# A change to a kernel

A Trainium2 kernel in Tile. Each change is traced through the code before it is run; then its result is given, and at the end why.

## The inputs

From the reference program:

~~~python
D_MODEL = 1024
BATCH = 1
SEQ = 128
DEPTH = 1
DEC_BATCH = 1
DEC_SEQ = 1024
PAST_LEN = 128
GRID_W = 64
MIX_WIDTH = D_MODEL
POOL_WIDTH = MIX_WIDTH // 2
LRU_WIDTH = MIX_WIDTH - POOL_WIDTH
IN_WIDTH = POOL_WIDTH + 2 * LRU_WIDTH
POOL_WINDOWS = (2, 4, 8, 16)
POOL_GROUPS = len(POOL_WINDOWS)
POOL_GROUP_DIM = POOL_WIDTH // POOL_GROUPS
LRU_HEADS = 8
LRU_HEAD_DIM = LRU_WIDTH // LRU_HEADS
CONV_WIDTH = 4
CONV_LEFT = 2
LRU_C = 8.0
N_DIRS = 2
D_FF = ((8 * D_MODEL + 3 * 256 - 1) // (3 * 256)) * 256
N_MOD = 6
NORM_EPS = 1e-6
kernel_name = 'hymba_pool_rglru_prefix_dit_step'
_drawn_inputs = setup_inputs
def setup_inputs(seed: int = 0) -> dict:
    key = jax.random.key(seed)
    ks = jax.random.split(key, 24)
    f32 = jnp.float32
    nrm = lambda k, shape, s: jax.random.normal(k, shape, f32) * s
    a0 = jax.random.uniform(ks[20], (DEPTH, N_DIRS, LRU_WIDTH), f32, minval=0.9, maxval=0.999)
    s0 = a0 ** (1.0 / LRU_C)
    lam = jnp.log(s0) - jnp.log1p(-s0)
    return {
        'x_prompt': nrm(ks[0], (BATCH, SEQ, D_MODEL), 1.0),
        'x_sample': nrm(ks[1], (DEC_BATCH, DEC_SEQ, D_MODEL), 1.0),
        'c': nrm(ks[2], (DEC_BATCH, D_MODEL), 1.0),
        'state_lru': nrm(ks[3], (DEC_BATCH, DEPTH, N_DIRS, LRU_WIDTH), 0.5),
        'c_ctx': nrm(ks[4], (D_MODEL,), 1.0),
        'w_mod': nrm(ks[5], (DEPTH, D_MODEL, N_MOD * D_MODEL), D_MODEL ** -0.5),
        'b_mod': nrm(ks[6], (DEPTH, N_MOD * D_MODEL), 0.01),
        'norm_mix_pre': 1.0 + nrm(ks[7], (DEPTH, D_MODEL), 0.05),
        'norm_mix_post': 1.0 + nrm(ks[8], (DEPTH, D_MODEL), 0.05),
        'norm_ffn_pre': 1.0 + nrm(ks[9], (DEPTH, D_MODEL), 0.05),
        'norm_ffn_post': 1.0 + nrm(ks[10], (DEPTH, D_MODEL), 0.05),
        'w_in': nrm(ks[11], (DEPTH, D_MODEL, IN_WIDTH), D_MODEL ** -0.5),
        'w_pool': nrm(ks[12], (DEPTH, POOL_GROUPS, POOL_GROUP_DIM, POOL_GROUP_DIM), POOL_GROUP_DIM ** -0.5),
        'pool_scale': 1.0 + nrm(ks[13], (DEPTH, POOL_WIDTH), 0.1),
        'conv_w': nrm(ks[14], (DEPTH, CONV_WIDTH, LRU_WIDTH), CONV_WIDTH ** -0.5),
        'conv_b': nrm(ks[15], (DEPTH, LRU_WIDTH), 0.01),
        'lru_w_a': nrm(ks[16], (DEPTH, N_DIRS, LRU_HEADS, LRU_HEAD_DIM, LRU_HEAD_DIM), LRU_HEAD_DIM ** -0.5),
        'lru_b_a': nrm(ks[17], (DEPTH, N_DIRS, LRU_WIDTH), 0.01),
        'lru_w_x': nrm(ks[18], (DEPTH, N_DIRS, LRU_HEADS, LRU_HEAD_DIM, LRU_HEAD_DIM), LRU_HEAD_DIM ** -0.5),
        'lru_b_x': nrm(ks[19], (DEPTH, N_DIRS, LRU_WIDTH), 0.01),
        'lru_lambda': lam,
        'w_out': nrm(ks[21], (DEPTH, MIX_WIDTH, D_MODEL), MIX_WIDTH ** -0.5),
        'w_ffn_in': nrm(ks[22], (DEPTH, D_MODEL, 2 * D_FF), D_MODEL ** -0.5),
        'w_ffn_out': nrm(ks[23], (DEPTH, D_FF, D_MODEL), D_FF ** -0.5),
    }
def setup_inputs(seed=0):
    import zlib
    import numpy as np
    out = dict(_drawn_inputs(seed))
    spreads = {}
    factors = {'state_lru': 3.714,
     'b_mod': 3.214,
     'pool_scale': 2.99,
     'conv_b': 3.501,
     'lru_b_a': 45.719,
     'lru_b_x': 8.0}
    for name, (base, spread) in spreads.items():
        noise = np.random.default_rng([zlib.crc32(name.encode()), seed]).standard_normal(out[name].shape)
        drawn = base * np.exp(spread * noise) if base else spread * noise
        out[name] = __import__('jax').numpy.asarray(drawn.astype(out[name].dtype))
    for name, factor in factors.items():
        out[name] = (out[name] * factor).astype(out[name].dtype)
    return out
~~~

## The kernel

This version passes the check below. Parts that the changes do not touch are left out, as marked.

~~~python
from contextlib import ExitStack
import concourse.bass as bass
import concourse.tile as tile
from concourse import mybir
from concourse._compat import with_exitstack
F32 = mybir.dt.float32
F32R = mybir.dt.float32r
I32 = mybir.dt.int32
AF = mybir.ActivationFunctionType
OP = mybir.AluOpType
D = 1024
KT = 8
SEQ = 128
T = 1152
NT = 9
TG = 384
NG = 3
FF = 22
LT = 4
GRID = 64
WINDOWS = (2, 4, 8, 16)
EPS = 1e-6
NSLOT = 19
PITCH = 80
PADW = 152 + 16 * PITCH
VEC = {}
_o = 0
for _n, _w in (("bm1", 16), ("bm2", 16), ("g1", 8), ("g2", 8), ("cw", 16), ("cb", 4), ("ps", 4),
               ("lam", 8), ("ba", 8), ("bx", 8), ("st", 8), ("edge", 64)):
    VEC[_n] = (_o, _w)
    _o += _w
NVEC = _o
SEM = 0.15
DMA_RATE = 360e3
# ... lines 35 to 40 stand in the diff
        self.tile = None
        self.users = 0
        self.seq = None
    @property
# ... lines 45 to 48 left out
    def all(self):
        return [(self, i) for i in range(self.n)]
# ... lines 51 to 54 left out
class Sched:
    def __init__(self, counts):
        self.ops = []
        self.counts = counts
# ... lines 59 to 63 left out
    def op(self, engs, fn, r=(), w=(), tset=None, prio=None, lat=0.0):
        o = Op()
        o.idx = len(self.ops)
        o.engs = engs
        o.tag = self.tag
        o.fn = fn
        o.tset = tset
        o.prio = o.idx + self.shift if prio is None else prio
        o.lat = lat
        deps = set()
        bufs = []
        for k in r:
            if k in self.lastw:
                deps.add(self.lastw[k])
        for k in w:
            if k in self.lastw:
                deps.add(self.lastw[k])
            deps.update(self.lastr.get(k, ()))
        for k in r:
            self.lastr.setdefault(k, []).append(o)
        for k in w:
            self.lastw[k] = o
            self.lastr[k] = []
        for k in list(r) + list(w):
            if isinstance(k[0], Buf) and k[0] not in bufs:
                bufs.append(k[0])
                k[0].users += 1
        o.deps = deps - {o}
        o.bufs = bufs
        o.start = o.end = None
        self.ops.append(o)
        return o
    def run(self):
        order = {}
# ... lines 98 to 102 left out
        nxt = {t: 0 for t in order}
        free = {t: [0.0] * self.counts[t] for t in order}
        left = {}
        bend = {}
        engs = {}
# ... lines 108 to 115 left out
        for o in self.ops:
            nd[o] = len(o.deps)
            for d in o.deps:
                succ.setdefault(d, []).append(o)
# ... lines 120 to 122 left out
        for b in {b for o in self.ops for b in o.bufs}:
            left[b] = b.users
        alive = set()
        cur_set = None
        dma_free = 0.0
        out = []
        n = len(self.ops)
# ... lines 130 to 136 stand in the diff
                    for d in o.deps:
                        x = d.end + lat_of(d.eng, e)
                        if x > t:
                            t = x
                    ok = True
# ... lines 142 to 175 stand in the diff
                cur_set = o.tset[0]
            o.eng = e
            o.start = t
            if e == "SP":
                s = max(t + 0.6, dma_free)
                dma_free = s + dur
                engs[e] = t + 0.1
                o.end = dma_free + DMA_LAT - 0.6
            else:
                o.end = t + dur
                engs[e] = o.end
            o.end += o.lat
# ... lines 188 to 194 stand in the diff
                left[b] -= 1
                if not left[b]:
                    free[b.tag].append(bend[b] + SEM)
                    free[b.tag].sort()
            for e2, _ in o.engs:
                cand[e2].remove(o)
            for s in succ.get(o, ()):
                nd[s] -= 1
                if not nd[s]:
                    enq(s)
            out.append(o)
        return out
def lat_of(a, b):
# ... lines 208 to 216 stand in the diff
    return (("ACT", cp(n, ps) + 0.093 * ptr),)
def c_dve(n, fast=False, ptr=0):
    return (("DVE", 0.068 + n * (0.52 if fast else 1.042) / 1000 + 0.067 * ptr),)
def c_any(n, ps=False):
    return c_act(n, ps) + c_dve(n, not ps)
SIG, EXP, SQ, GEL, SIL, TANH = ("sig",), ("exp",), ("sqrt",), ("gelu",), ("silu",), ("sig", "exp", "gelu", "silu")
@with_exitstack
def kernel_body(ctx: ExitStack, tc: tile.TileContext, x, cT, vec, rows, w_modA, w_modB, w_in, w_gate,
                      w_pool, w_out, w_fi, w_fo, y, st_out):
    nc = tc.nc
    const = ctx.enter_context(tc.tile_pool(name="const", bufs=1))
    sp = ctx.enter_context(tc.tile_pool(name="slots", bufs=1))
# ... lines 229 to 240 stand in the diff
        def fn(e):
            k = {a: (b() if callable(b) else b) for a, b in kw.items()}
            nc.scalar.activation(dst(), src(), func, **k)
        return S.op(c_act(n, ps, ptr), fn, r, w, tset)
    def anycopy(dst, src, w, r, n, ps=False, engs=None):
        def fn(e):
            if e == "ACT":
                nc.scalar.activation(dst(), src(), AF.Copy)
            else:
                nc.vector.tensor_copy(dst(), src())
        return S.op(engs or c_any(n, ps), fn, r, w)
# ... lines 252 to 259 left out
    def dve(fn, w, r, n, fast=False, ptr=0):
        return S.op(c_dve(n, fast, ptr), lambda e: fn(), r, w)
    def tt(dst, a, b, w, r, n, op=OP.mult):
        return dve(lambda: nc.vector.tensor_tensor(dst(), a(), b(), op=op), w, r, n)
# ... lines 264 to 267 left out
    def pool(fn, w, r, dur):
        return S.op((("POOL", dur),), lambda e: fn(), r, w)
# ... lines 270 to 272 left out
    class Unit:
        def __init__(self, src, tag="ring"):
            raw = sb("raw", "raw", (128, 1024))
            dma(lambda: raw.t, lambda: src, raw.all(), [], 524288)
            self.h = h = sb("uh", tag, (128, 1024), F32R)
            self.l = l = sb("ul", tag, (128, 1024), F32R)
            split(lambda: raw.t, lambda: h.t, lambda: l.t, h.all(), l.all(), raw.all(), 1024)
    def rsqrt_mean(ss):
        r = tiny("r")
        a = sb("a", "tiny", (128, 2), n=2)
        act(lambda: a.t[:, 0:1], lambda: ss.t[:, 0:1], [a[0]], ss.all(), AF.Sqrt, 1, tset=SQ, scale=1.0 / D,
            bias=epsc)
        dve(lambda: nc.vector.tensor_scalar(a.t[:, 1:2], ss.t[:, 0:1], -0.5 / D, -0.5 * EPS, op0=OP.mult, op1=OP.add),
            [a[1]], ss.all(), 1)
        def fn():
            nc.vector.reciprocal(r.t[:, 0:1], a.t[:, 0:1])
            nc.vector.scalar_tensor_tensor(r.t[:, 1:2], r.t[:, 0:1], a.t[:, 1:2], r.t[:, 0:1],
                                           op0=OP.mult, op1=OP.mult)
            nc.vector.scalar_tensor_tensor(r.t[:, 0:1], r.t[:, 1:2], 1.5, r.t[:, 0:1], op0=OP.add, op1=OP.mult)
        S.op((("DVE", 0.6),), lambda e: fn(), a.all(), r.all())
# ... lines 293 to 298 stand in the diff
    LO = const.tile([128, KT, T], F32R, name="LO")
    sT = const.tile([128, KT, 2, 16], F32, name="sT")
    s1 = const.tile([128, KT, 2], F32, name="s1")
    b1 = const.tile([128, KT, 2], F32, name="b1")
    s2 = const.tile([128, KT, 2], F32, name="s2")
    b2 = const.tile([128, KT, 2], F32, name="b2")
    sm = const.tile([128, 8, 6], F32, name="sm")
    stT = const.tile([128, 2, LT], F32, name="stT")
    gdram = dram.tile([2, 2, D], F32, name="gdram")
    x1d = dram.tile([T, D], F32, name="x1d")
# ... lines 309 to 312 left out
    def V(name):
        o, w = VEC[name]
        return vt[:, o:o + w]
    VK = [("vt",)]
    dma(lambda: cv, lambda: cT, [("cv",)], [], 8192)
# ... lines 318 to 323 stand in the diff
        tset=SIL)
    xs = {}
    def load_x(t):
        xt = sb("xt", shape=(128, D))
        dma(lambda: xt.t, lambda: x[t * 128:(t + 1) * 128], xt.all(), [], 524288)
        return xt
    def load_modA(q):
        ts = []
        for i in range(4):
            w = sb("wm", "f", (128, 2, 2, 256))
            dma(lambda w=w, i=i: w.t, lambda i=i: w_modA[q, :, 2 * i:2 * i + 2], w.all(), [], 524288)
# ... lines 335 to 341 stand in the diff
        r = rsqrt_mean(ss)
        dve(lambda: nc.vector.tensor_scalar(xn.t, xt.t, r.t[:, 0:1], None, op0=OP.mult), xn.all(),
            xt.all() + r.all(), 1024, True, 1)
        for g in range(2):
            pt = bank("pt")
            def tr(g=g, pt=pt):
                for i in range(4):
                    k = 4 * g + i
                    nc.tensor.transpose(pt.t[:, i * 128:(i + 1) * 128], xn.t[:, k * 128:(k + 1) * 128], ident)
            pe(tr, pt.all(), xn.all() + [("id",)], 0.43)
# ... lines 352 to 357 stand in the diff
                for i in range(4):
                    d, p = stage[4 * g + i].t[:, t * 128:(t + 1) * 128], pt.t[:, i * 128:(i + 1) * 128]
                    if e == "ACT":
                        nc.scalar.activation(d, p, AF.Copy)
                    else:
                        nc.vector.tensor_copy(d, p)
# ... lines 364 to 369 stand in the diff
                for kt in (2 * i, 2 * i + 1):
                    for j in range(4):
                        kind, kk = divmod(j, 2)
                        nc.tensor.matmul(pm.t[32 * j:32 * j + 32, 0:128], sT[:, kt].rearrange("p a b -> p (a b)"),
                                         ws[i].t[:, kt % 2, kind, kk * 128:(kk + 1) * 128],
                                         start=kt == 0, stop=kt == KT - 1)
            pe(fn, pm.all(), ws[i].all() + [("sT",)], 0.33)
        mr = sb("mr", "mr", (128, 256))
        anycopy(lambda: mr.t[:, 0:128], lambda: pm.t[:, 0:128], mr.all(), pm.all(), 128, True)
        pt = bank("pt")
        pe(lambda: nc.tensor.transpose(pt.t[:, 0:128], mr.t[:, 0:128], ident), pt.all(), mr.all() + [("id",)], 0.2)
        o, _ = VEC["bm1"]
        ks = slice(2 * q, 2 * q + 2)
        def fin():
            pv = pt.t[:, 0:128].rearrange("p (a b v r) -> p a b v r", a=2, b=2, v=2)[:, :, :, :, 0]
            bm = vt[:, o:o + 16].rearrange("p (a k) -> p a k", a=2)[:, :, ks]
            nc.vector.tensor_tensor(s1[:, ks], pv[:, 1], bm[:, 1, :, None].to_broadcast([128, 2, 2]), op=OP.add)
            g = V("g1")[:, ks]
            nc.vector.scalar_tensor_tensor(s1[:, ks], s1[:, ks], 1.0, g[:, :, None].to_broadcast([128, 2, 2]),
                                           op0=OP.add, op1=OP.mult)
# ... lines 390 to 395 stand in the diff
            dve(lambda a=a, b=b, v=v: nc.vector.tensor_scalar(
                stage[k].t[:, a:b], stage[k].t[:, a:b], s1[:, k, v:v + 1], b1[:, k, v:v + 1],
                op0=OP.mult, op1=OP.add), sk, [("mod1", k // 2)], b - a, True, 2)
        c = slice(tg * TG, (tg + 1) * TG)
        split(lambda: stage[k].t[:, c], lambda: HT[:, k, c], lambda: LO[:, k, c], K("H", [k], TT(tg)),
              K("L", [k], TT(tg)), sk, TG)
# ... lines 402 to 407 stand in the diff
                wh = u.h.t[:, k * 128:(k + 1) * 128]
                wl = u.l.t[:, k * 128:(k + 1) * 128]
                for i, (w, src) in enumerate(((wh, HT), (wh, LO), (wl, HT))):
                    for tg in tgs:
                        mm(ps[tg].t[:, :TG], w, src[:, k, tg * TG:(tg + 1) * TG],
                           k == 0 and i == 0, k == KT - 1 and i == 2)
            pe(fn, [b for tg in tgs for b in ps[tg].all()], u.h.all() + u.l.all() + K("H", [k], ts) + K("L", [k], ts),
               0.48 * len(tgs))
    us = {}
    def evac_x(j, tg, p):
# ... lines 418 to 428 left out
        else:
            anycopy(lambda: u.t[:, 5 + tg * TG:5 + (tg + 1) * TG], lambda: p.t[:, :TG], [u[tg]], p.all(), TG, True)
    mix = {}
    def evac(m, tg, p):
        if m < 4:
            evac_x(m, tg, p)
        else:
# ... lines 436 to 443 stand in the diff
    wu = {m: None for m in range(12)}
    wu[0] = Unit(w_in[0])
    for t in range(3):
        stage_x(t)
# ... lines 448 to 454 stand in the diff
            for m in M0[1:]:
                wu[m] = Unit(w_in[m])
            for t in range(3, 6):
                xs[t] = load_x(t)
        if q < 3:
            wmq.append(load_modA(q + 1))
# ... lines 461 to 463 left out
        for tg in range(2):
# ... lines 465 to 471 left out
        for tg in range(2):
# ... lines 473 to 478 left out
        pend[m][2] = bank()
        gemm_in(wu[m], pend[m], range(KT), (2,))
        evac(m, 2, pend[m][2])
    ls, e_, z_, zz, q_, ncl = (sm[:, :, i] for i in range(6))
    cl = ls
# ... lines 484 to 491 left out
    def lsig2():
        nc.gpsimd.tensor_tensor(z_, z_, e_, op=OP.mult)
        nc.gpsimd.tensor_tensor(zz, z_, z_, op=OP.mult)
        nc.gpsimd.tensor_scalar(q_, zz, 1.0 / 17, 1.0 / 15, op0=OP.mult, op1=OP.add)
        for n in (13, 11, 9, 7, 5, 3, 1):
            nc.gpsimd.tensor_tensor(q_, q_, zz, op=OP.mult)
            nc.gpsimd.tensor_scalar(q_, q_, 1.0 / n, None, op0=OP.add)
        nc.gpsimd.tensor_tensor(q_, q_, z_, op=OP.mult)
        nc.gpsimd.tensor_scalar(q_, q_, 2.0, None, op0=OP.mult)
        nc.gpsimd.tensor_tensor(ls, ls, q_, op=OP.subtract)
    pool(lsig2, [("ls",)], [("e",), ("z",), ("zz",)], 5.0)
    def lsig3():
        nc.vector.tensor_scalar(ncl, ls, -8.0, 0.0, op0=OP.mult, op1=OP.max)
        nc.vector.tensor_scalar(cl, ncl, -1.0, None, op0=OP.mult)
# ... lines 506 to 511 stand in the diff
        for (a, b), o in zip(SEG, (0, 3)):
            act(lambda a=a, b=b, o=o: xb.t[:, a:b], lambda a=a, b=b, o=o: u.t[:, o + a + 2:o + b + 2], xb.all(),
                u.all() + VK, AF.Identity, b - a, ptr=2, bias=V("cb")[:, j:j + 1], scale=cw[:, 2:3])
            for k in (0, 1, 3):
                dve(lambda a=a, b=b, o=o, k=k: nc.vector.scalar_tensor_tensor(
                    xb.t[:, a:b], u.t[:, o + a + k:o + b + k], cw[:, k:k + 1], xb.t[:, a:b],
                    op0=OP.mult, op1=OP.add), xb.all(), u.all(), b - a, ptr=1)
        xh = sb("xh", dt=F32R)
        xl = sb("xl", dt=F32R)
        split(lambda: xb.t, lambda: xh.t, lambda: xl.t, xh.all(), xl.all(), xb.all(), T)
        raw = sb("graw", "raw", (128, 1024))
        dma(lambda: raw.t[:, :512], lambda: w_gate[j], raw.all(), [], 262144)
# ... lines 524 to 530 stand in the diff
                wc = slice((2 * d + ax) * 128, (2 * d + ax + 1) * 128)
                o = sb("ri", n=3)
                (it if ax else rt)[d] = o
                bias = V("bx" if ax else "ba")[:, d * 4 + j:d * 4 + j + 1]
                for tg in range(NG):
                    c = slice(tg * TG, (tg + 1) * TG)
                    p = bank("pt")
                    def g(c=c, p=p, wc=wc):
                        mm(p.t[:, :TG], gh.t[:, wc], xh.t[:, c], True, False)
                        mm(p.t[:, :TG], gh.t[:, wc], xl.t[:, c], False, False)
                        mm(p.t[:, :TG], gl.t[:, wc], xh.t[:, c], False, True)
# ... lines 542 to 589 stand in the diff
        raw = sb("praw", "raw", (128, 1024))
        dma(lambda: raw.t[:, :512], lambda: w_pool, raw.all(), [], 262144)
        ph = sb("ph", "gw", (128, 512), F32R)
        pl = sb("pl", "gw", (128, 512), F32R)
        split(lambda: raw.t[:, :512], lambda: ph.t, lambda: pl.t, ph.all(), pl.all(), raw.all(), 512)
        pw["h"], pw["l"] = ph, pl
# ... lines 596 to 601 stand in the diff
            nc.gpsimd.memset(X.t[:, 0:8], 0.0)
            nc.gpsimd.memset(X.t[:, 136:152], 0.0)
            nc.gpsimd.memset(X.t[:, 152:].rearrange("p (r c) -> p r c", c=PITCH)[:, :, GRID:], 0.0)
        pool(z, [X[3]], [], 0.4)
        def ev(m, tg, p):
            if tg == 0:
                copy2(((lambda: X.t[:, 8:136], lambda: p.t[:, 0:128]),
                       (lambda: rows_of(X.t, 0, 4), lambda: p.t[:, 128:384].rearrange("p (r c) -> p r c", c=GRID))),
                      [X[0]], p.all())
            else:
# ... lines 612 to 626 stand in the diff
        mix[g] = mx
        def edges():
            el, er = vt[:, e0:e0 + hw], vt[:, e0 + 8:e0 + 8 + hw - 1]
            nc.vector.tensor_tensor(W.t[:, 8:8 + hw], W.t[:, 8:8 + hw], el, op=OP.mult)
            wl = rows_of(W.t, 0, 16)
            nc.vector.tensor_tensor(wl[:, :, 0:hw], wl[:, :, 0:hw], el[:, None, :].to_broadcast([128, 16, hw]),
                                    op=OP.mult)
            if hw > 1:
                nc.vector.tensor_tensor(W.t[:, 137 - hw:136], W.t[:, 137 - hw:136], er, op=OP.mult)
                nc.vector.tensor_tensor(wl[:, :, GRID + 1 - hw:], wl[:, :, GRID + 1 - hw:],
                                        er[:, None, :].to_broadcast([128, 16, hw - 1]), op=OP.mult)
# ... lines 638 to 647 left out
        split(lambda: mx.t, lambda: mh.t, lambda: ml.t, mh.all(), ml.all(), mx.all(), T)
        wc = slice(g * 128, (g + 1) * 128)
        for tg in range(NG):
            c = slice(tg * TG, (tg + 1) * TG)
            p = bank("pt")
            def f(c=c, p=p):
                mm(p.t[:, :TG], pw["h"].t[:, wc], mh.t[:, c], True, False)
                mm(p.t[:, :TG], pw["h"].t[:, wc], ml.t[:, c], False, False)
                mm(p.t[:, :TG], pw["l"].t[:, wc], mh.t[:, c], False, True)
            pe(f, p.all(), pw["h"].all() + pw["l"].all() + mh.all() + ml.all(), 0.48)
# ... lines 658 to 667 stand in the diff
                def fn(raw=raw, kt=kt):
                    for j in range(4):
                        nc.tensor.matmul(pm.t[32 * j:32 * j + 32, 0:256], sT[:, kt].rearrange("p a b -> p (a b)"),
                                         raw.t[:, j * 256:(j + 1) * 256], start=kt == 0, stop=kt == KT - 1)
                pe(fn, pm.all(), raw.all() + [("sT",)], 0.25)
            mr = sb("mr2", "mr", (128, 256))
            anycopy(lambda: mr.t, lambda: pm.t[:, 0:256], mr.all(), pm.all(), 256, True)
            pt = bank("pt")
            def tr():
                for b in range(2):
                    nc.tensor.transpose(pt.t[:, b * 128:(b + 1) * 128], mr.t[:, b * 128:(b + 1) * 128], ident)
# ... lines 679 to 697 left out
            S.op((("DVE", 0.67),), lambda e: rowfn(), mr.all() + rt.all(), gr.all())
            for jj in range(2):
                for v in range(2):
                    p0 = 32 * jj + 16 * v
                    c0 = jj * 512 + hf * 256
                    dma(lambda v=v, c0=c0: gdram[grp, v:v + 1, c0:c0 + 256], lambda p0=p0, gr=gr: gr.t[p0:p0 + 1, :],
                        [("gd", grp, v, jj, hf)], gr.all(), 1024)
        half(0)
        half(1)
    def g_rows(grp, v, tag="s"):
        g = sb("grow", tag, shape=(128, D))
# ... lines 709 to 721 stand in the diff
    dma(lambda: st_out, lambda: stT.rearrange("p a b -> p (a b)"), [("sto",)],
# ... lines 723 to 733 stand in the diff
                for n in range(2):
                    mm(ps[n].t, a[:, k, c], w.t[:, n * 512:(n + 1) * 512], first and i == 0, last and i == 2)
# ... lines 736 to 741 stand in the diff
        xt = load_x(t)
        s = sb("s", shape=(128, D))
        ss2 = tiny("ss2")
        for n in range(2):
            act(lambda n=n: s.t[:, n * 512:(n + 1) * 512], lambda n=n: ps[n].t, s.all() + ss2.all(), ps[n].all(),
                AF.Square, 512, True, accum_out=lambda n=n: ss2.t[:, n:n + 1])
        ss = tiny("ss")
        tt(lambda: ss.t[:, 0:1], lambda: ss2.t[:, 0:1], lambda: ss2.t[:, 1:2], ss.all(), ss2.all(), 1, OP.add)
# ... lines 750 to 758 left out
        def consume(g, pt):
            def fn(e):
                for i in range(4):
                    k = 4 * g + i
                    p = pt.t[:, i * 128:(i + 1) * 128]
                    if e == "ACT":
                        nc.scalar.activation(hf.t[:, k], p, AF.Identity, bias=b2[:, k, v:v + 1],
                                             scale=s2[:, k, v:v + 1])
                    else:
                        nc.vector.tensor_scalar(hf.t[:, k], p, s2[:, k, v:v + 1], b2[:, k, v:v + 1],
                                                op0=OP.mult, op1=OP.add)
            S.op((("ACT", 1.38), ("DVE", 1.28)), fn, pt.all() + [("mod2", a, b) for a in range(2) for b in range(2)],
                 [hf[4 * g + i] for i in range(4)])
        norm_T(xt, consume, s)
# ... lines 773 to 794 stand in the diff
        for tg in range(NG):
# ... lines 796 to 802 stand in the diff
            c = slice(tg * TG, (tg + 1) * TG)
            tt(lambda c=c: sg.t[:, c], lambda c=c: sg.t[:, c], lambda tg=tg: pup[tg].t[:, :TG], [sg[tg]],
               pup[tg].all(), TG)
        gh = sb("gh", "u" if f == FF - 1 else "s", dt=F32R)
        gl = sb("gl", "u" if f == FF - 1 else "s", dt=F32R)
        split(lambda: sg.t[:, :T], lambda: gh.t, lambda: gl.t, gh.all(), gl.all(), sg.all(), T)
        gs[f] = (gh, gl)
    acc = {}
    un = {}
# ... lines 812 to 823 stand in the diff
                    def fn(f=f, ps=ps, tk=tk, ns=ns):
                        gh, gl = gs[f]
                        for i, (a, w) in enumerate(((gh, un[f].h), (gh, un[f].l), (gl, un[f].h))):
                            for n in ns:
                                mm(ps[n].t, a.t[:, tk], w.t[:, n * 512:(n + 1) * 512],
                                   f == fs[0] and i == 0, f == fs[-1] and i == 2)
                    pe(fn, [k for n in ns for k in ps[n].all()],
                       gs[f][0].all() + gs[f][1].all() + un[f].h.all() + un[f].l.all(), 0.64 * len(ns))
            if first:
                acc[t] = sb("acc", shape=(128, D), n=2)
            for n in range(2):
                nn = slice(n * 512, (n + 1) * 512)
                a = acc[t]
                if first:
                    anycopy(lambda a=a, nn=nn: a.t[:, nn], lambda n=n, ps=ps: ps[n].t, [a[n]], ps[n].all(), 512, True)
                else:
                    tt(lambda a=a, nn=nn: a.t[:, nn], lambda a=a, nn=nn: a.t[:, nn], lambda n=n, ps=ps: ps[n].t,
                       [a[n]], ps[n].all(), 512, OP.add)
            if last:
# ... lines 843 to 848 stand in the diff
        x1 = sb("x1", "raw", shape=(128, D), n=2)
        dma(lambda: x1.t, lambda: x1d[t * 128:(t + 1) * 128], x1.all(), [("x1d", t)], 524288)
        a = acc[t]
        junk = sb("jk", "ring", shape=(128, D), n=2)
        H2 = [slice(0, 512), slice(512, 1024)]
        ss = sb("ss", "tiny", (128, 2), n=2)
        if t < NT - 1:
            act(lambda: junk.t, lambda: a.t, junk.all() + [ss[0]], a.all(), AF.Square, 1024,
# ... lines 857 to 863 left out
        for n, c in enumerate(H2) if t == NT - 1 else ((None, slice(0, 1024)),):
            ak, xk = (a.all(), x1.all()) if n is None else ([a[n]], [x1[n]])
            w = c.stop - c.start
            dve(lambda c=c: nc.vector.scalar_tensor_tensor(a.t[:, c], a.t[:, c], r.t[:, 0:1], G2[v].t[:, c],
                                                           op0=OP.mult, op1=OP.mult),
                ak, r.all() + G2[v].all(), w, ptr=1)
            tt(lambda c=c: x1.t[:, c], lambda c=c: x1.t[:, c], lambda c=c: a.t[:, c], xk, ak, w, OP.add)
            dma(lambda c=c: y[t * 128:(t + 1) * 128, c], lambda c=c: x1.t[:, c], [("y", t, n)], xk, 512 * w)
    ffn_in(0)
# ... lines 873 to 882 stand in the diff
        globals()["DEBUG"](order)
    for o in order:
        o.fn(o.eng)
def _pack(i):
    import numpy as np
    def f(n):
        a = np.asarray(i[n])
        return a[0] if n not in ("c_ctx",) else a
# ... lines 891 to 899 left out
    for g, w in enumerate(WINDOWS):
        hw = w // 2
# ... lines 902 to 918 left out
    for grp, (b, n) in enumerate(((bm[2], f("norm_mix_post")), (bm[5], f("norm_ffn_post")))):
# ... lines 920 to 935 left out
    w_fo = f("w_ffn_out").reshape(FF, 128, D)
# ... lines 937 to 939 left out
def kernel(**inputs):
# ... lines 941 to 946 left out
    for n, a in packed.items():
        arrays["in_" + n] = a
        args.append(nc.dram_tensor("in_" + n, a.shape, mybir.dt.from_np(a.dtype), kind="ExternalInput").ap())
    args.append(nc.dram_tensor("out_y", (T, D), F32, kind="ExternalOutput").ap())
    args.append(nc.dram_tensor("out_st", (128, 8), F32, kind="ExternalOutput").ap())
# ... lines 952 to 955 left out
    st = np.asarray(r.results[0]["out_st"]).reshape(128, 2, LT).transpose(1, 2, 0).reshape(1, 1, 2, 512)
    return (yv[:SEQ].reshape(1, SEQ, D), yv[SEQ:].reshape(1, T - SEQ, D), np.ascontiguousarray(st))
~~~

## The check

Each version is built for the chip and then run in the instruction-level simulator with its race detector on. The run must end, and the outputs must be finite and agree with the reference within bounds. A version can fail by a data race, a semaphore race, a deadlock, NaN or inf, wrong values, a read of memory that it has not written, or a refusal by the build. The simulator fills memory that was never written with NaN and refuses most reads of bytes that still belong to an earlier tile. Tile gives a tile its slot at its first write; tiles of one tag take their slots in the order in which the code first writes them, while other ready work may be reordered; a deadlock over slots is found when the kernel is built.

## Change 1, to the kernel above

~~~diff
--- before.py
+++ after.py
@@ -35,6 +35,8 @@
 DMA_LAT = 2.1
 TABLE = 1.283
 TABLE_PEN = 400
+DMA_AHEAD = 2.0
+TABLE_WAIT = 1.0
 class Buf:
     def __init__(self, sched, tag, make, n=1):
         self.s, self.tag, self.make, self.n = sched, tag, make, n
@@ -130,7 +132,7 @@
         while len(out) < n:
             best = None
             for e, lst in cand.items():
-                ef = engs.get(e, 0.0)
+                ef = max(engs.get(e, 0.0), dma_free - DMA_AHEAD) if e == "SP" else engs.get(e, 0.0)
                 eb = None
                 for o in lst:
                     t = ef
@@ -142,34 +144,36 @@
                     need = {}
                     for b in o.bufs:
                         if b not in alive:
-                            i = need.get(b.tag, 0)
-                            seq = b.seq
-                            p = nxt[b.tag] + i
-                            fl = free[b.tag]
-                            if p >= len(seq) or i >= len(fl):
-                                ok = False
+                            need.setdefault(b.tag, []).append(b)
+                    for tag, bs in need.items():
+                        fl = free[tag]
+                        i = nxt[tag]
+                        seq = order[tag]
+                        skipped = got = 0
+                        while got < len(bs):
+                            b = seq[i]
+                            if b in bs:
+                                got += 1
+                            elif b not in alive:
+                                skipped += 1
+                            i += 1
+                            if skipped + got > len(fl):
                                 break
-                            need[b.tag] = i + 1
-                            if fl[i] > t:
-                                t = fl[i]
+                        if got < len(bs) or skipped + got > len(fl):
+                            ok = False
+                            break
+                        t = max(t, fl[skipped + got - 1])
                     if not ok:
                         continue
-                    for tag, c in need.items():
-                        if any(b not in seq_part for b in o.bufs if b not in alive and b.tag == tag
-                               for seq_part in (o_seq(b, nxt, c),)):
-                            ok = False
-                            break
-                    if not ok:
-                        continue
-                    pen = TABLE_PEN if (e == "ACT" and o.tset and cur_set not in o.tset) else 0
-                    key = (t, o.prio + pen)
+                    sw = e == "ACT" and o.tset and cur_set not in o.tset
+                    key = (t + TABLE_WAIT if sw else t, o.prio + (TABLE_PEN if sw else 0))
                     if eb is None or key < eb[0]:
-                        eb = (key, o, e)
+                        eb = (key, o, e, t)
                 if eb is not None and (best is None or eb[0] < best[0]):
                     best = eb
             if best is None:
                 raise RuntimeError("stuck at op %d of %d" % (len(out), n))
-            (t, _), o, e = best
+            _, o, e, t = best
             dur = dict(o.engs)[e]
             if e == "ACT" and o.tset and cur_set not in o.tset:
                 dur += TABLE
@@ -188,7 +192,9 @@
             for b in o.bufs:
                 if b not in alive:
                     alive.add(b)
-                    nxt[b.tag] += 1
+                    seq = order[b.tag]
+                    while nxt[b.tag] < len(seq) and seq[nxt[b.tag]] in alive:
+                        nxt[b.tag] += 1
                     free[b.tag].sort()
                     free[b.tag].pop(0)
                 bend[b] = max(bend.get(b, 0.0), o.end)
@@ -208,9 +214,6 @@
     if a == b:
         return 0.13 if a == "DVE" else 0.04 if a == "ACT" else 0.0
     return 0.22 if "PE" in (a, b) else 0.15
-def o_seq(b, nxt, c):
-    p = nxt[b.tag]
-    return b.seq[p:p + c]
 def cp(n, ps=False):
     return (0.051 if ps else 0.093) + n / 1200.0
 def c_act(n, ps=False, ptr=0):
@@ -229,12 +232,16 @@
     psp = ctx.enter_context(tc.tile_pool(name="ps", bufs=1, space=bass.MemoryType.PSUM))
     dram = ctx.enter_context(tc.tile_pool(name="dram", bufs=1, space=bass.MemoryType.DRAM))
     ctx.enter_context(tc.manual_schedule())
-    counts = {"s": 16, "f": 4, "ring": 6, "raw": 3, "u": 3, "gw": 2, "mr": 2, "tiny": 24, "ps": 6, "pt": 2}
+    counts = {"s": 16, "f": 4, "ring": 6, "raw": 3, "u": 3, "gw": 2, "mr": 2, "tiny": 24, "ps": 5, "pt": 2, "pm": 1}
     S = Sched(counts)
     def sb(name, tag="s", shape=(128, T), dt=F32, n=1):
         return S.buf(tag, lambda: sp.tile(list(shape), dt, name=name, tag=tag, bufs=counts[tag]), n)
     def bank(tag="ps"):
         return S.buf(tag, lambda: psp.tile([128, 512], F32, name=tag, tag=tag, bufs=counts[tag]))
+    cyc = [0]
+    def cbank():
+        cyc[0] += 1
+        return bank("pm" if cyc[0] % 6 == 0 else "ps")
     def tiny(name="ti"):
         return sb(name, "tiny", (128, 2))
     def act(dst, src, w, r, func=AF.Copy, n=None, ps=False, tset=None, ptr=0, **kw):
@@ -293,6 +300,7 @@
         return r
     cv = const.tile([128, KT, 2], F32, name="cv")
     vt = const.tile([128, NVEC], F32, name="vt")
+    ones = const.tile([128, 1], F32, name="ones")
     epsc = const.tile([128, 1], F32, name="epsc")
     ident = const.tile([128, 128], F32, name="ident")
     HT = const.tile([128, KT, T], F32R, name="HT")
@@ -318,6 +326,7 @@
     dma(lambda: vt, lambda: vec, VK, [], 86016)
     jp = sb("jp", "u", (128, 128), I32)
     pool(lambda: nc.gpsimd.iota(jp.t, pattern=[[1, 128]], base=0, channel_multiplier=-1), jp.all(), [], 0.3)
+    pool(lambda: nc.gpsimd.memset(ones, 1.0), [("ones",)], [], 0.05)
     pool(lambda: nc.gpsimd.memset(epsc, EPS), [("epsc",)], [], 0.05)
     dve(lambda: nc.vector.tensor_scalar(ident, jp.t, 0.0, None, op0=OP.is_equal), [("id",)], jp.all(), 128)
     act(lambda: sT, lambda: cv[:, :, :, None].to_broadcast([128, KT, 2, 16]), [("sT",)], [("cv",)], AF.Silu, 256,
@@ -335,7 +344,7 @@
             ts.append(w)
         return ts
     def norm_T(xt, consume, xn=None):
-        xn = xn or sb("xn", "u", (128, D))
+        xn = xn or sb("xn", "s", (128, D))
         ss = tiny("ss")
         act(lambda: xn.t, lambda: xt.t, xn.all() + ss.all(), xt.all() + [("epsc",)], AF.Square, 1024,
             accum_out=lambda: ss.t[:, 0:1])
@@ -352,6 +361,7 @@
             consume(g, pt)
     stage = [sb(f"st{k}", n=NT) for k in range(KT)]
     def stage_x(t):
+        S.tag = f"x{t}"
         xt = xs.pop(t)
         def consume(g, pt):
             def fn(e):
@@ -364,6 +374,7 @@
             S.op((("ACT", 0.65), ("DVE", 0.8)), fn, pt.all(), [stage[4 * g + i][t] for i in range(4)])
         norm_T(xt, consume)
     def mod_quarter(q, ws):
+        S.tag = f"modq{q}"
         pm = bank("pt")
         for i in range(4):
             def fn(i=i):
@@ -390,6 +401,7 @@
             nc.vector.tensor_tensor(b1[:, ks], pv[:, 0], bm[:, 0, :, None].to_broadcast([128, 2, 2]), op=OP.add)
         S.op((("DVE", 0.3),), lambda e: fin(), pt.all() + VK, [("mod1", q)])
     def make_h(k, tg):
+        S.tag = f"h{k}{tg}"
         parts = [(0, 128, 0), (128, 384, 1)] if tg == 0 else [(tg * TG, (tg + 1) * TG, 1)]
         sk = [stage[k][t] for t in TT(tg)]
         for a, b, v in parts:
@@ -402,6 +414,7 @@
     def mm(out, lhsT, rhs, first, last):
         nc.tensor.matmul(out, lhsT, rhs, start=first, stop=last)
     def gemm_in(u, ps, ks, tgs):
+        S.tag = S.tag if S.tag[:2] in ("ff", "un") else "m0"
         ts = [t for tg in tgs for t in TT(tg)]
         for k in ks:
             def fn(k=k, lo=0):
@@ -436,8 +449,7 @@
             if m not in mix:
                 mix[m] = sb(f"mix{m}", n=3)
             g = mix[m]
-            act(lambda: g.t[:, tg * TG:(tg + 1) * TG], lambda: p.t[:, :TG], [g[tg]], p.all(), AF.Gelu_apprx_tanh, TG,
-                True, GEL)
+            anycopy(lambda: g.t[:, tg * TG:(tg + 1) * TG], lambda: p.t[:, :TG], [g[tg]], p.all(), TG, True)
     for t in range(3):
         xs[t] = load_x(t)
     wmq = [load_modA(0)]
@@ -448,7 +460,7 @@
     pend = {}
     M0 = (0, 4, 1)
     for m in M0:
-        pend[m] = {0: bank(), 1: bank()}
+        pend[m] = {0: bank(), 1: bank("pm" if m == M0[2] else "ps")}
     for q in range(4):
         mod_quarter(q, wmq[q])
         if q == 0:
@@ -506,6 +518,7 @@
     S.op((("DVE", 0.3),), lambda e: lsig3(), [("ls",)], [("cl",)])
     SEG = ((0, 128), (128, T))
     def lru(j):
+        S.tag = f"lru{j}"
         u = us.pop(j)
         xb = sb("xb")
         cw = V("cw")[:, 4 * j:4 * j + 4]
@@ -524,7 +537,6 @@
         gh = sb("gh", "gw", (128, 512), F32R)
         gl = sb("gl", "gw", (128, 512), F32R)
         split(lambda: raw.t[:, :512], lambda: gh.t, lambda: gl.t, gh.all(), gl.all(), raw.all(), 512)
-        hs = []
         rt, it = {}, {}
         for d in range(2):
             for ax in range(2):
@@ -542,48 +554,55 @@
                     pe(g, p.all(), gh.all() + gl.all() + xh.all() + xl.all(), 0.48)
                     act(lambda o=o, c=c: o.t[:, c], lambda p=p: p.t[:, :TG], [o[tg]], p.all() + VK, AF.Sigmoid, TG,
                         True, SIG, 1, bias=bias)
+        av = {}
         for d in range(2):
-            r, ig = rt[d], it[d]
-            i8 = d * 4 + j
-            a = sb("a")
-            hs.append(lru_dir(j, d, r, ig, a, i8, xb))
-        tt(lambda: hs[0].t, lambda: hs[0].t, lambda: hs[1].t, hs[0].all(), hs[1].all(), T, OP.add)
-        return hs[0]
-    def lru_dir(j, d, r, ig, a, i8, xb):
-        act(lambda: a.t, lambda: r.t, a.all(), r.all() + [("cl",)], AF.Exp, T, tset=EXP, ptr=1,
-            scale=cl[:, i8:i8 + 1])
-        act(lambda: r.t, lambda: r.t, r.all(), [("cl",)], AF.Tanh, T, tset=TANH, ptr=1, scale=ncl[:, i8:i8 + 1])
-        sq = sb("sq")
-        def square(e):
-            if e == "ACT":
-                nc.scalar.activation(sq.t, a.t, AF.Square)
-            else:
-                nc.vector.tensor_tensor(sq.t, a.t, a.t, op=OP.mult)
-        S.op(c_act(T) + c_dve(T), square, a.all(), sq.all())
-        dve(lambda: nc.vector.scalar_tensor_tensor(r.t, sq.t, 1.0, r.t, op0=OP.add, op1=OP.mult), r.all(), sq.all(), T)
-        act(lambda: r.t, lambda: r.t, r.all(), [], AF.Sqrt, T, tset=SQ)
-        tt(lambda: ig.t, lambda: ig.t, lambda: xb.t, ig.all(), xb.all(), T)
-        tt(lambda: ig.t, lambda: ig.t, lambda: r.t, ig.all(), r.all(), T)
-        h = r
-        def scan():
-            for s, (lo, hi) in enumerate(SEG):
-                init = V("st")[:, i8:i8 + 1] if s else 0.0
-                sl = slice(lo, hi) if d == 0 else slice(hi - 1, lo - 1 if lo else None, -1)
-                nc.vector.tensor_tensor_scan(h.t[:, sl], a.t[:, sl], ig.t[:, sl], init, op0=OP.mult, op1=OP.add)
-            fc = 127 if d == 0 else 0
-            nc.vector.tensor_copy(stT[:, d, j:j + 1], h.t[:, fc:fc + 1])
-        S.op((("DVE", 1.5),), lambda e: scan(), a.all() + ig.all() + VK, h.all() + [("stT", d, j)])
-        return h
+            r, i8 = rt[d], d * 4 + j
+            a = av[d] = sb("a")
+            act(lambda a=a, r=r: a.t, lambda r=r: r.t, a.all(), r.all() + [("cl",)], AF.Exp, T, tset=EXP, ptr=1,
+                scale=cl[:, i8:i8 + 1])
+            act(lambda r=r: r.t, lambda r=r: r.t, r.all(), [("cl",)], AF.Tanh, T, tset=TANH, ptr=1,
+                scale=ncl[:, i8:i8 + 1])
+            sq = sb("sq")
+            def square(e, sq=sq, a=a):
+                if e == "ACT":
+                    nc.scalar.activation(sq.t, a.t, AF.Square)
+                else:
+                    nc.vector.tensor_tensor(sq.t, a.t, a.t, op=OP.mult)
+            S.op(c_act(T) + c_dve(T), square, a.all(), sq.all())
+            dve(lambda r=r, sq=sq: nc.vector.scalar_tensor_tensor(r.t, sq.t, 1.0, r.t, op0=OP.add, op1=OP.mult),
+                r.all(), sq.all(), T)
+            ig = it[d]
+            tt(lambda ig=ig: ig.t, lambda ig=ig: ig.t, lambda: xb.t, ig.all(), xb.all(), T)
+        for d in range(2):
+            r = rt[d]
+            act(lambda r=r: r.t, lambda r=r: r.t, r.all(), [], AF.Sqrt, T, tset=SQ)
+        for d in range(2):
+            r, ig, a, i8 = rt[d], it[d], av[d], d * 4 + j
+            tt(lambda ig=ig: ig.t, lambda ig=ig: ig.t, lambda r=r: r.t, ig.all(), r.all(), T)
+            def scan(d=d, h=r, a=a, ig=ig, i8=i8):
+                for s, (lo, hi) in enumerate(SEG):
+                    init = V("st")[:, i8:i8 + 1] if s else 0.0
+                    sl = slice(lo, hi) if d == 0 else slice(hi - 1, lo - 1 if lo else None, -1)
+                    nc.vector.tensor_tensor_scan(h.t[:, sl], a.t[:, sl], ig.t[:, sl], init, op0=OP.mult, op1=OP.add)
+                fc = 127 if d == 0 else 0
+                nc.vector.tensor_copy(stT[:, d, j:j + 1], h.t[:, fc:fc + 1])
+            S.op((("DVE", 1.5),), lambda e, f=scan: f(), a.all() + ig.all() + VK, r.all() + [("stT", d, j)])
+        tt(lambda: rt[0].t, lambda: rt[0].t, lambda: rt[1].t, rt[0].all(), rt[1].all(), T, OP.add)
+        return rt[0]
     def full_unit(m, ev=evac):
+        S.tag = f"unit{m}"
         if wu[m] is None:
             wu[m] = Unit(w_in[m])
         ps = {tg: bank() for tg in range(NG)}
-        gemm_in(wu[m], ps, range(KT), range(NG))
-        for tg in range(NG):
-            ev(m, tg, ps[tg])
+        for tgs in ((0, 1), (2,)):
+            gemm_in(wu[m], ps, range(KT), tgs)
+            for tg in tgs:
+                ev(m, tg, ps[tg])
         wu[m] = None
     def fin(j, hsum):
+        S.tag = f"fin{j}"
         m = mix[4 + j]
+        act(lambda: m.t, lambda: m.t, m.all(), [], AF.Gelu_apprx_tanh, T, tset=GEL)
         tt(lambda: m.t, lambda: m.t, lambda: hsum.t, m.all(), hsum.all(), T)
     pw = {}
     def load_pool_w():
@@ -596,6 +615,7 @@
     def rows_of(t, r0, r1):
         return t[:, 152:].rearrange("p (r c) -> p r c", c=PITCH)[:, r0:r1, :GRID]
     def pool_unit(g):
+        S.tag = f"pool{g}"
         w = WINDOWS[g]
         X = sb("X", "u", (128, PADW), n=4)
         def z():
@@ -612,15 +632,25 @@
                 anycopy(lambda: rows_of(X.t, 6 * tg - 2, 6 * tg + 4),
                         lambda: p.t[:, :TG].rearrange("p (r c) -> p r c", c=GRID), [X[tg]], p.all(), TG, True)
         full_unit(8 + g, ev)
+        S.tag = f"pool{g}"
         lo, hi = 0, PADW
         prev = X
-        for lev in range(g + 1):
+        if g < 2:
+            for lev in range(g + 1):
+                W = sb("W", "u", (128, PADW))
+                s, sr = (1, 0) if lev == 0 else (WINDOWS[lev - 1] // 2,) * 2
+                lo, hi = lo + s, hi - sr
+                tt(lambda W=W, lo=lo, hi=hi: W.t[:, lo:hi], lambda p=prev, lo=lo, hi=hi, s=s: p.t[:, lo - s:hi - s],
+                   lambda p=prev, lo=lo, hi=hi, s=sr: p.t[:, lo + s:hi + s], W.all(), prev.all(), PADW, OP.add)
+                prev = W
+        else:
+            C = sb("C", "u", (128, PADW))
+            dve(lambda: nc.vector.tensor_tensor_scan(C.t, ones.to_broadcast([128, PADW]), X.t, 0.0,
+                                                     op0=OP.mult, op1=OP.add), C.all(), X.all() + [("ones",)], PADW)
             W = sb("W", "u", (128, PADW))
-            s, sr = (1, 0) if lev == 0 else (WINDOWS[lev - 1] // 2,) * 2
-            lo, hi = lo + s, hi - sr
-            tt(lambda W=W, lo=lo, hi=hi: W.t[:, lo:hi], lambda p=prev, lo=lo, hi=hi, s=s: p.t[:, lo - s:hi - s],
-               lambda p=prev, lo=lo, hi=hi, s=sr: p.t[:, lo + s:hi + s], W.all(), prev.all(), PADW, OP.add)
-            prev = W
+            lo, hi = w // 2 + 1, PADW - w // 2
+            tt(lambda: W.t[:, lo:hi], lambda: C.t[:, lo + w // 2 - 1:hi + w // 2 - 1],
+               lambda: C.t[:, lo - w // 2 - 1:hi - w // 2 - 1], W.all(), C.all(), PADW, OP.subtract)
         e0 = VEC["edge"][0] + 16 * g
         hw = w // 2
         mx = sb(f"mix{g}", n=3)
@@ -658,10 +688,11 @@
             act(lambda c=c: mx.t[:, c], lambda p=p: p.t[:, :TG], [mx[tg]], p.all() + VK, AF.Identity, TG, True, ptr=1,
                 scale=V("ps")[:, g:g + 1])
     def mod_group(grp):
+        S.tag = f"modg{grp}"
         rt = sb("rows", shape=(128, 2, 512))
         dma(lambda: rt.t[0:64], lambda: rows[grp], rt.all(), [], 262144)
         def half(hf):
-            pm = bank("pt")
+            pm = bank("pm")
             for kt in range(KT):
                 raw = sb("mraw", "f", (128, 1024))
                 dma(lambda raw=raw, kt=kt: raw.t, lambda kt=kt: w_modB[grp, hf, kt], raw.all(), [], 524288)
@@ -709,13 +740,14 @@
         dma(lambda: g.t, lambda: gdram[grp, v:v + 1, :].to_broadcast([128, D]), g.all(),
             [("gd", grp, v, jj, hf) for jj in range(2) for hf in range(2)], 524288)
         return g
+    mod_group(0)
     for j in range(4):
         for m in (j, 4 + j):
             if m not in M0:
                 full_unit(m)
         fin(j, lru(j))
-        if j in (1, 2):
-            mod_group(j - 1)
+        if j == 0:
+            mod_group(1)
     load_pool_w()
     for g in (3, 2, 1, 0):
         pool_unit(g)
@@ -723,11 +755,13 @@
         [("stT", d, j) for d in range(2) for j in range(4)], 4096)
     KO = (4, 5, 6, 3, 7, 2, 1, 0)
     wo = {}
+    S.tag = "wo"
     for k in KO:
         wo[k] = Unit(w_out[k], tag="ring" if k in KO[:2] else "f" if k in KO[2:4] else "s")
         split(lambda k=k: mix[k].t, lambda k=k: HT[:, k], lambda k=k: LO[:, k], K("H", [k], range(NT)),
               K("L", [k], range(NT)), mix[k].all(), T)
     def gemm_out_mm(k, t, ps, first, last):
+        S.tag = f"gout{t}"
         c = slice(t * 128, (t + 1) * 128)
         def fn():
             for i, (a, w) in enumerate(((HT, wo[k].h), (HT, wo[k].l), (LO, wo[k].h))):
@@ -736,6 +770,7 @@
         pe(fn, ps[0].all() + ps[1].all(), wo[k].h.all() + wo[k].l.all() + K("H", [k], [t]) + K("L", [k], [t]), 1.28)
     G1 = {}
     def post_mix(t, ps):
+        S.tag = f"post{t}"
         v = 1 if t else 0
         if v not in G1:
             G1[v] = g_rows(0, v)
@@ -773,22 +808,23 @@
         c = slice(t * 128, (t + 1) * 128)
         split(lambda: hf.t, lambda: HT[:, :, c], lambda: LO[:, :, c], K("H", range(KT), [t]),
               K("L", range(KT), [t]), hf.all(), 1024)
-    pg = {t: (bank(), bank()) for t in range(3)}
+    pg = {t: (cbank(), cbank()) for t in range(3)}
     for i, k in enumerate(KO):
         for t in range(3):
             gemm_out_mm(k, t, pg[t], i == 0, i == KT - 1)
     for t in range(3):
         post_mix(t, pg[t])
     for t in range(3, NT):
-        ps = (bank(), bank())
+        ps = (cbank(), cbank())
         for i, k in enumerate(KO):
             gemm_out_mm(k, t, ps, i == 0, i == KT - 1)
         post_mix(t, ps)
     gs = {}
     def ffn_in(f):
+        S.tag = f"ffi{f}"
         ug = Unit(w_fi[f, 0])
         uu = Unit(w_fi[f, 1])
-        pgate = {tg: bank() for tg in range(NG)}
+        pgate = {tg: cbank() for tg in range(NG)}
         for tgs in ((0, 1), (2,)) if f == 0 else (range(NG),):
             gemm_in(ug, pgate, range(KT), tgs)
         sg = sb("sg", "u", (128, PADW), n=3)
@@ -796,7 +832,7 @@
             c = slice(tg * TG, (tg + 1) * TG)
             act(lambda c=c: sg.t[:, c], lambda tg=tg: pgate[tg].t[:, :TG], [sg[tg]], pgate[tg].all(), AF.Silu, TG,
                 True, SIL)
-        pup = {tg: bank() for tg in range(NG)}
+        pup = {tg: cbank() for tg in range(NG)}
         for tgs in ((0, 1), (2,)) if f == 0 else (range(NG),):
             gemm_in(uu, pup, range(KT), tgs)
         for tg in range(NG):
@@ -812,12 +848,15 @@
     chunks = [(f, f + 1) for f in range(0, 18, 2)] + [(18, 19, 20, 21)]
     def fo_units(fs):
         for f in fs:
-            un[f] = Unit(w_fo[f], tag="ring" if f >= 20 else "f")
+            if f not in un:
+                un[f] = Unit(w_fo[f], tag="ring" if f >= 20 else "f")
     def ffn_out(fs):
+        S.tag = f"ffo{fs[0]}"
         first, last = fs[0] == 0, fs[-1] == FF - 1
         for t in range(NT):
             tk = slice(t * 128, (t + 1) * 128)
-            ps = (bank(), bank())
+            pt_ = not last or t % 2 == 0
+            ps = (bank("pt"), bank("pt")) if pt_ else (bank(), bank())
             tail = t == NT - 1 and last
             for ns in ((0,), (1,)) if tail else ((0, 1),):
                 for f in fs:
@@ -843,6 +882,7 @@
                 final(t)
     G2 = {}
     def final(t):
+        S.tag = f"final{t}"
         v = 1 if t else 0
         if v not in G2:
             G2[v] = g_rows(1, v, "raw")
@@ -873,10 +913,11 @@
     ffn_in(1)
     nf = 2
     for fs in chunks:
-        fo_units(fs)
+        fo_units(fs[:2])
         while nf <= min(fs[-1] + 1, FF - 1):
             ffn_in(nf)
             nf += 1
+        fo_units(fs)
         ffn_out(fs)
     order = S.run()
     if globals().get("DEBUG"):
~~~

### Trace

1. The hunks, in order.
- Constants `DMA_AHEAD` and `TABLE_WAIT`: scheduler timing only.
- `Sched.run`: SP issue time, slot reservation per tag, the choice key, advance of `nxt`; `o_seq` removed.
- Counts: `"ps": 6` becomes 5, with a new tag `"pm": 1`; new `cbank()`.
- New const tile `ones` [128,1] with a POOL memset.
- `xn` moves from tag `u` to `s`.
- `S.tag` labels throughout.
- Gate `evac`: plain copy; the Gelu moves to `fin`.
- `pend` for the third M0 unit puts bank 1 in `pm`.
- `lru`: `lru_dir` inlined, its stages grouped over both directions.
- `full_unit`: token groups (0,1), then (2).
- `pool_unit`: for g >= 2 a running sum `C` and one subtraction replace the doubling levels.
- `mod_group`: its bank is `pm`; both calls come earlier.
- Output GEMM and FFN banks: `cbank()` or `pt`; `fo_units` can be called twice.

2. Scheduler reservation. Can `b = seq[i]` run off the list? `nxt` advances only across a prefix of alive buffers, so every buffer in `bs` lies at or after `nxt[tag]`; the loop finds all of them or breaks on `skipped + got > len(fl)`. An op may now take a slot ahead of an earlier buffer, but only if a slot remains for each skipped one. Does that put tile writes in an order the emission does not have? Ops are emitted by `for o in order: o.fn(o.eng)`, and the new `best` unpack `_, o, e, t` matches `eb = (key, o, e, t)`. The four fields agree. How `order` is built (lines 98 to 102) is left out, so a "stuck" error cannot be computed in full.

3. PSUM total. 5 + 2 + 1 = 8 tiles of [128,512] fp32, each 2048 bytes per partition, which is one bank. The Trainium skill's PSUM page gives 8 banks of 2 KiB. At M0 the pending banks are ps: 2 + 2 + 1 = 5, and pm: 1. `pend[m][2] = bank()` is a sixth ps request, available once an earlier one is evacuated. `mod_group(0)` takes `pm` after M0 in op order. Each accumulation has its own tile; none shares a bank with another group. This closes as far as printed.

4. `ones`. Written by `pool(lambda: nc.gpsimd.memset(ones, 1.0), [("ones",)], ...)` and read by the scan with `[("ones",)]` in its reads, so the write precedes it. A step-0 fp32 SBUF source is a read, and both scan inputs start at partition 0, so the different-quadrant hazard of the Trainium skill's VectorE page does not arise. The size is 4 bytes per partition.

5. Gelu. `evac` copies the raw product into `mix[m]` by token group; `fin` applies Gelu in place over `m.all()`, then multiplies by `hsum`. Both `full_unit(m)` and the M0 evacuation come before `fin`, and writing `m.all()` depends on the last writer of each of the three keys. Gelu is applied once. Closed.

6. `lru`. For d = 0, `Exp` reads r into a, then `Tanh` overwrites r; the tracker's `lastr` gives the write-after-read edge. `sq` holds a squared, and r becomes (sq + 1)·tanh, then its square root. `ig` is multiplied by xb, then by r. The scan writes r after `ig` has consumed it and names `r.all()` as its write. `f=scan` and the default arguments bind each d separately. The arithmetic is that of the removed `lru_dir`.

7. `pool_unit`, X. X has 152 + 16·80 = 1432 columns. The memsets cover 0:8, 136:152 and columns 64 to 79 of each row; the evacuations fill 8:136 and the 16 rows of 64. All 1432 are written before the scan, whose reads include `X.all()`. C is then written across the whole of PADW. Cancellation in the subtraction: the running sum covers 1432 values, so the fp32 rounding is small beside a window sum; no failure follows from it here.

8. Is the window the same? The old levels for w = 16 sum X[i-8] to X[i+7]. The new one takes C[i+7] - C[i-9], the same sixteen terms. The formula is right wherever it is evaluated.

9. Where is it evaluated? `lo, hi = w // 2 + 1, PADW - w // 2`.
- g = 2, w = 8: lo = 5, hi = 1428. C is read from column 5 + 4 - 1 = 8 and from column 0.
- g = 3, w = 16: lo = 9, hi = 1424. C is read from 9 + 8 - 1 = 16 and from 9 - 8 - 1 = 0.

The first prompt token lies in column 8, by `X.t[:, 8:136]`. The last needed column is 152 + 15·80 + 63 = 1415, below both upper bounds. For g = 2, column 8 is inside. For g = 3 the write starts at 9, so W column 8 is outside.

10. Did the old code reach column 8? Its lows were 1, then 2, 4 and 8: the last level started at s = 4 beyond 4, so lo = 8. Column 8 was written. The new bound moves one column inward because `lo - w // 2 - 1` must not be negative, and at w = 16 that one column is a token. The padding in front of the prompt is exactly 8 columns, with no spare column for C[-1].

11. Who else writes W[:, 8] before a read? `W` is a fresh `sb("W", "u", (128, PADW))`; its only write before the edge work is the subtraction over 9:1424. Then `edges` has `nc.vector.tensor_tensor(W.t[:, 8:8 + hw], W.t[:, 8:8 + hw], el, op=OP.mult)` with hw = 8, reading columns 8 to 15. Column 8 of all 128 partitions is read unwritten. The call of `edges` and the following consumer are in lines 638 to 647, left out, but the in-place multiply itself reads the byte.

12. What is in those bytes? Tag `u` has 3 slots, shared earlier by `jp` and other buffers; `pool_unit(3)` runs first of the four and after the conv inputs. X and C hold two slots, and W takes one that an earlier tile used or that was never filled at that column. Either way, this is a read of memory that this tile has not written, on every schedule. A NaN there would be a consequence of the same read.

13. Remaining places. `ffn_out` takes two `pt` banks per token tile (or two `ps` on odd t in the last chunk). `fo_units(fs[:2])` followed by `fo_units(fs)` skips loaded units by `if f not in un`. The last chunk holds 18 and 19 in `f` (four slots, two per unit) and 20 and 21 in `ring`. `cbank()` gives every sixth bank from `pm`. Nothing printed fails here.

14. Weighing. A build-time "stuck" or slot cycle from the reordered `mod_group` calls and new reservation would be met earlier, but no printed line shows one. The unwritten column 8 of W for w = 16 is certain on any schedule that reaches pool unit 3. The forecast is a refused read of unwritten or stale bytes in `edges`, with NaN in the first prompt token as the nearest alternative.

Verdict before the run: it reads memory that it has not written, or goes out of bounds (chance of passing: 4 in 100).

### Result

The version read memory that it had not written, or went out of bounds.

~~~text
RuntimeError: Attempt to read data for sbuf tensor W_2175 (id: 233) accessed memory that's potentially conflicting with
  - u_1064 (line 238, id: 134)
~~~

## Trying a fix

Steps 9 to 11 found it: W_2175 is the window tile, whose column 8 stays unwritten at w = 16, and u_1064 is the earlier tile on those bytes. A repair must supply W[:, 8] = C[:, 15], since the missing C[:, -1] is an empty sum.

~~~diff
--- before.py
+++ after.py
@@ -652,4 +652,5 @@
             tt(lambda: W.t[:, lo:hi], lambda: C.t[:, lo + w // 2 - 1:hi + w // 2 - 1],
                lambda: C.t[:, lo - w // 2 - 1:hi - w // 2 - 1], W.all(), C.all(), PADW, OP.subtract)
+            dve(lambda: nc.vector.tensor_copy(W.t[:, w // 2:w // 2 + 1], C.t[:, w - 1:w]), W.all(), C.all(), 1)
         e0 = VEC["edge"][0] + 16 * g
         hw = w // 2
~~~

The copy writes column 8 from C[:, 15] at w = 16, the sum of X columns 0 to 15, before the edge multiply, because both name W.all(). At w = 8 it writes column 4, which no printed line reads. No tile is added, so the slots stay at three for tag u. The new risks are small: a slightly shifted schedule, rounding in the running sum, and a fault in the output GEMM or the FFN that this stop hid. Chance of passing: 77 in 100.

The patched version passed the check.

The run confirms that the first prompt token's window sum was the missing write; the patched version was not run on a chip. The patch cures the fault and gives up nothing of the change: one narrow copy is added, needed by the printed lines only at `w` = 16. "because both name W.all()" guesses, for the edge multiply, at left-out lines. The run did not test whether the copy at `w` = 8 is needed.

## Why change 1 failed

The rule comes from the check's text and the message: most reads of bytes that still belong to an earlier tile are refused, this one among them. The `edges` lines were safe in the passing kernel because its four doubling levels ended with `lo` = 8.

A chip would be harmed: by the code, the first prompt token in this group's 128 channels would take the conv input's leftover as its window sum (not run).

The trace in hindsight. The cause named is the real one, and steps 9 to 11 decided it. One sentence of step 3 is false by the printed code: `mod_quarter` and `mod_group` each keep four accumulations in the one bank they call `pm`, at `pm.t[32 * j:32 * j + 32, ...]`, so groups do share a bank. They lie in different 32-partition quadrants, so this did no harm. The result settles step 12's alternative: the slot had been used by an earlier tile. It also closes step 2's doubt about a stuck scheduler, since the program was built and reached the simulator. Step 2 rested on the left-out building of `order`, step 11 on the left-out call of `edges`. The pass of the patched version bears out that no second fault that the check can see lay behind the first.

To carry over. When a windowed sum is rebuilt as a difference of running sums in a padded tile, compute its first written column for the widest window and compare it with the first column read; an inclusive running sum needs one more leading column than the window itself, or a separate write of the first window sum, as in the patch.
